# A change to a kernel

A Trainium2 kernel in Tile. Each change is traced through the code before it is run; then its result is given, and at the end why.

## The inputs

From the reference program:

~~~python
D_MODEL = 1024
BATCH = 1
SEQ = 512
DEPTH = 1
CHUNK = 64
Q_BLOCK = 128
A_HEADS = 8
A_HEAD_DIM = D_MODEL // 16
A_WIDTH = A_HEADS * A_HEAD_DIM
POOL_WINDOWS = (2, 4, 8, 16)
POOL_GROUPS = len(POOL_WINDOWS)
POOL_WIDTH = D_MODEL // 4
POOL_GROUP_DIM = POOL_WIDTH // POOL_GROUPS
CONV_WIDTH = D_MODEL // 4
CONV_K = 3
N_BRANCH = 3
MIX_WIDTH = A_WIDTH + POOL_WIDTH + CONV_WIDTH
D_FF = 4 * D_MODEL
RMS_EPS = 1e-6
NEG_INF = -1e30
IN_COLS = 3 * A_WIDTH + A_HEADS + POOL_WIDTH + 3 * CONV_WIDTH + N_BRANCH * D_MODEL
DEPTH_2 = 2
QBLOCK = 128
MAX_STREAM_OFFSET = 4096
D_SSD = D_MODEL
SSD_HEADDIM = 64
SSD_HEADS = D_SSD // SSD_HEADDIM
SSD_GROUPS = 4
D_STATE = 128
SSD_CONV = 4
SSD_CHUNK = CHUNK
D_CONV = D_MODEL
CONF_KERNEL = 31
DIFF_HEADS = 8
DIFF_DK = 64
DIFF_DV = 2 * DIFF_DK
D_ATTN = DIFF_HEADS * DIFF_DV
ROT_DIM = DIFF_DK // 4
ROPE_THETA = 500000.0
EPS = 1e-6
LN_EPS = 1e-5
N_EVEN = (DEPTH_2 + 1) // 2
N_ODD = DEPTH_2 // 2
EVEN_IN = sum(EVEN_SPLITS)
def setup_inputs(seed=0):
    out = dict(first_inputs(seed))
    for name, value in second_inputs(seed + 1).items():
        if name != "x":
            out[name + "_2"] = value
    return out
def setup_inputs(seed=0):
    import zlib
    import numpy as np
    out = dict(_drawn_inputs(seed))
    spreads = {}
    factors = {'g_mix_post': 2.772,
     'g_ff_pre': 2.807,
     'g_ff_post': 2.988,
     'b_f': 64.0,
     'pool_scale': 2.783,
     'a_conv_b_2': 3.073,
     'a_d_skip_2': 3.163,
     'a_dw_b_2': 5.842,
     'a_ln_w_2': 4.495,
     'a_ln_b_2': 8.0,
     'c_q_norm_w_2': 5.778,
     'c_k_norm_w_2': 5.145,
     'c_lq1_2': 4.558,
     'c_lk1_2': 8.0,
     'c_lk2_2': 8.0,
     'c_subln_w_2': 4.233}
    for name, (base, spread) in spreads.items():
        noise = np.random.default_rng([zlib.crc32(name.encode()), seed]).standard_normal(out[name].shape)
        drawn = base * np.exp(spread * noise) if base else spread * noise
        out[name] = __import__('jax').numpy.asarray(drawn.astype(out[name].dtype))
    for name, factor in factors.items():
        out[name] = (out[name] * factor).astype(out[name].dtype)
    return out
~~~

## The kernel

This version passes the check below. Parts that the changes do not touch are left out, as marked.

~~~python
import math
from contextlib import ExitStack
from itertools import chain
import numpy as np
import concourse.bass as bass
import concourse.tile as tile
from concourse import mybir
F32 = mybir.dt.float32
F32R = mybir.dt.float32r
BF16 = mybir.dt.bfloat16
AF = mybir.ActivationFunctionType
ALU = mybir.AluOpType
AX = mybir.AxisListType
P = 128
S = 512
D = 1024
NT = S // P
KB = D // P
NEG = -1e30
RMS_EPS = 1e-6
_COLS = [
    ("c", 8), ("b_ada", 48), ("g_mix_pre", 8), ("g_mix_post", 8), ("g_ff_pre", 8), ("g_ff_post", 8),
    ("pool_scale", 2), ("conv_w", 6), ("a_norm_w", 8), ("a_conv_w", 64), ("a_conv_b", 16), ("a_ssd_norm_w", 8),
    ("a_dw_w", 248), ("a_dw_b", 8), ("a_ln_w", 8), ("a_ln_b", 8), ("c_norm_w", 8), ("c_qn", 1), ("c_kn", 1), ("c_subln_w", 1),
]
_ROWS = [("b_f", 8), ("a_dt_bias", 16), ("a_a_log", 16), ("a_d_skip", 16), ("c_q16", 16), ("c_k16", 16),
         ("c_lq1", 64), ("c_lk1", 64), ("c_lq2", 64), ("c_lk2", 64), ("inv", 8)]
LAM_INIT = 0.8 - 0.6 * math.exp(-0.3 * 1)
C1 = 6.28125
C2 = float(np.float32(0.0019352436065673828))
C3 = 2 * math.pi - C1 - C2
_OFF = {}
_n = 0
for _name, _w in _COLS + _ROWS:
    _OFF[_name] = (_n, _w)
    _n += _w
NCOLS = _n
BACC = dict(dynamic_dma_scratch_size=1024)
MARKS = []
PS_A = {"g": 2, "s": 3, "p": 2, "o": 1}
PS_E = {"g": 2, "p": 2, "o": 2, "c": 2}
SB_A = {"t4": 4, "t2": 6, "ta": 9, "aa": 2}
SB_FF = {"t4": 4, "t2": 14, "aa": 1}
SB_E = {"t4": 3, "tc": 7, "ta": 5, "tk": 4, "u": 3, "tl": 3}
SB_O = {"t4": 2, "t2": 6, "ta": 12, "tk": 2}
NW = 3
TCKW = dict(schedule_with_timeline_sim=True)
class Background:
    def __init__(self):
        self.jobs, self.credit, self.rate = [], 0.0, 0.0
    def add(self, job):
        self.jobs.append(job)
    def keep(self, n):
        while len(self.jobs) > n:
            self.step()
    def step(self):
        if next(self.jobs[0], None) is None:
            self.jobs.pop(0)
    def pump(self, c):
        self.credit += c * self.rate
        while self.credit > 0 and self.jobs:
            self.step()
            self.credit -= 0.66
        self.credit = min(self.credit, 0.0) if not self.jobs else self.credit
BG = Background()
def run(gen):
    for c in gen:
        BG.pump(c)
def fill(gen, want):
    got = 0.0
    while got < want:
        c = next(gen, None)
        if c is None:
            return
        got += c
        BG.pump(c)
def weave(main, filler):
    for want in main:
        fill(filler, want)
class Net:
    def __init__(self, ctx, tc, a):
        self.tc, self.nc, self.a = tc, tc.nc, a
        nc = self.nc
        pool = lambda name, **kw: ctx.enter_context(tc.tile_pool(name=name, bufs=1, **kw))
        self.cp = pool("cp")
        self.wp = pool("wp")
        self.ap = pool("ap")
        self.sm = pool("sm")
        self.dp = pool("dp", space=bass.MemoryType.DRAM)
        self.ctx = ctx
        self.phase_ctx = None
        self.phase(PS_A, SB_A)
        self.setup()
    def mark(self, label):
        ins = self.nc.cur_bb.bb.instructions
        MARKS.append((int(ins[-1].name.split("-")[1]) + 1, label))
    def phase(self, psum, sbuf):
        if self.phase_ctx is not None:
            self.phase_ctx.close()
        self.phase_ctx = self.ctx.enter_context(ExitStack())
        en = self.phase_ctx.enter_context
        self.ps = en(self.tc.tile_pool(name="ps", bufs=1, space=bass.MemoryType.PSUM, reuse_waits="tile"))
        self.tp = en(self.tc.tile_pool(name="tp", bufs=1, reuse_waits="tile"))
        self.psn, self.sbn = psum, sbuf
    def low(self, n=4000):
        return self.tc.high_priority(offset=-n)
    def bank(self, tag="g"):
        return self.ps.tile([P, 512], F32, tag=tag, name=f"ps_{tag}", bufs=self.psn[tag])
    def a8(self, shape, dt=F32, name="a8"):
        return self.ap.tile(shape, dt, tag="a8", name=name, bufs=12)
    def t4(self, shape, dt=F32, name="t4"):
        return self.tp.tile(shape, dt, tag="t4", name=name, bufs=self.sbn["t4"])
    def t2(self, shape, dt=F32, name="t2", tag="t2"):
        return self.tp.tile(shape, dt, tag=tag, name=name, bufs=self.sbn[tag])
    def small(self, n, name, bufs=3):
        return self.sm.tile([P, n], F32, tag=name, name=name, bufs=bufs)
    def col(self, name, i=0, n=1):
        o, w = _OFF[name]
        assert i + n <= w
        return self.cols[:, o + i:o + i + n]
    def setup(self):
        nc, cp = self.nc, self.cp
        self.cols = cp.tile([P, NCOLS], F32, name="cols")
        nc.sync.dma_start(out=self.cols, in_=self.a["cols"])
        kc = cp.tile([P, 2 * P], F32, name="kc")
# ... lines 126 to 128 left out
        self.ones = cp.tile([P, P], F32, name="ones")
        nc.vector.memset(self.ones, 1.0)
        self.neghalf = cp.tile([P, 1], F32, name="neghalf")
        nc.vector.memset(self.neghalf, -0.5)
        self.masks = self.t2([P, 2 * P], name="masks")
        self.ident_bf = cp.tile([P, P], BF16, name="ident_bf")
        self.trineg_bf = cp.tile([P, P], BF16, name="trineg_bf")
        self.segneg_bf = cp.tile([P, P], BF16, name="segneg_bf")
    def setup2(self):
        nc = self.nc
        nc.gpsimd.tensor_copy(out=self.ident_bf, in_=self.ident)
        nc.gpsimd.tensor_copy(out=self.trineg_bf, in_=self.masks[:, 0:P])
        nc.gpsimd.tensor_copy(out=self.segneg_bf, in_=self.masks[:, P:2 * P])
        self.odd_consts()
    def wtile(self, src, nk, ncol, extra=False):
        nc = self.nc
        raw = self.wp.tile([P, nk, ncol], F32, tag="raw", name="raw", bufs=2)
        nc.sync.dma_start(out=raw, in_=src.rearrange("(k p) c -> p k c", p=P))
        if extra:
            hi, lo = (self.a8([P, nk, ncol], F32R, name=n) for n in ("whi_x", "wlo_x"))
        else:
            hi = self.wp.tile([P, nk, ncol], F32R, tag="whi", name="whi", bufs=NW)
            lo = self.wp.tile([P, nk, ncol], F32R, tag="wlo", name="wlo", bufs=NW)
        step = max(1, 1024 // ncol)
        for k0 in range(0, nk, step):
            sl = slice(k0, min(nk, k0 + step))
            self.split(raw[:, sl], hi[:, sl], lo[:, sl])
        return hi, lo
    def split(self, full, hi, lo, pool=False):
        nc = self.nc
        nc.scalar.activation(out=hi, in_=full, func=AF.Copy)
        (nc.gpsimd if pool else nc.vector).tensor_tensor(out=lo, in0=full, in1=hi.bitcast(F32), op=ALU.subtract)
    def mm3(self, out, lh, ll, rh, rl, first, last):
        nc = self.nc
        nc.tensor.matmul(out, lh, rh, start=first, stop=False)
        nc.tensor.matmul(out, lh, rl, start=False, stop=False)
        nc.tensor.matmul(out, ll, rh, start=False, stop=last)
    def gemm_f(self, out, w, c0, act, kbs, t0=0, t1=S, first=True, last=True):
        for n, kb in enumerate(kbs):
            hi, lo = act[0][kb // 4], act[1][kb // 4]
            self.mm3(out, w[0][:, n, c0:c0 + P], w[1][:, n, c0:c0 + P],
                     hi[:, kb % 4, t0:t1], lo[:, kb % 4, t0:t1],
                     first and n == 0, last and n == len(kbs) - 1)
            yield 0.65 * (t1 - t0) / S
    def gemm_t(self, out, ws, act, t, kbs, first=True, last=True):
        for n, kb in enumerate(kbs):
            hi, lo = act[0][kb // 4], act[1][kb // 4]
            wh, wl = ws[n // 4]
            self.mm3(out, hi[:, kb % 4, t * P:(t + 1) * P], lo[:, kb % 4, t * P:(t + 1) * P],
                     wh[:, n % 4], wl[:, n % 4], first and n == 0, last and n == len(kbs) - 1)
            yield 0.65
    def wt2(self, w, c0, base=0, extra=False):
        return [self.wtile(w[base + i * 512:base + (i + 1) * 512, c0:c0 + 512], 4, 512, extra and i == 1) for i in range(2)]
    def act_tiles(self, nk=8, name="h"):
        return ([self.a8([P, 4, S], F32R, name=f"{name}_hi") for _ in range(nk // 4)],
                [self.a8([P, 4, S], F32R, name=f"{name}_lo") for _ in range(nk // 4)])
    def rstd(self, ssq, n, eps=RMS_EPS, w=1):
        nc = self.nc
        ms = self.small(w, f"ms{w}")
        nc.vector.tensor_scalar(out=ms, in0=ssq, scalar1=1.0 / n, scalar2=eps, op0=ALU.mult, op1=ALU.add)
        r = self.small(w, f"rs{w}")
        nc.gpsimd.tensor_tensor(out=r, in0=ms, in1=self.neghalf.to_broadcast([P, w]), op=ALU.pow)
        return r
    def norm_pre(self, x):
        nc = self.nc
        ssq = self.small(1, "ssq")
        junk = self.t2([P, D], BF16, name="junk")
        nc.scalar.activation(out=junk, in_=x, func=AF.Square, accum_out=ssq)
        r = self.rstd(ssq, D)
        xr = self.t4([P, D], name="xr")
        nc.vector.tensor_scalar(out=xr, in0=x, scalar1=r, scalar2=None, op0=ALU.mult)
        return xr
    def norm_post(self, xr, t, scol, bcol, act):
        nc = self.nc
        for h in range(2):
# ... lines 204 to 208 left out
            for f in range(4):
                i = h * 4 + f
                kw = dict(bias=bcol[:, i:i + 1]) if bcol is not None else {}
                nc.scalar.activation(out=full[:, f, :], in_=pt[:, f * P:(f + 1) * P], func=AF.Identity,
                                     scale=scol[:, i:i + 1], **kw)
# ... lines 214 to 229 left out
    def ada_raw(self, j, half, wide=False):
        raw = self.a8([P, 4, 512], name="raw_a") if wide else self.wp.tile([P, 4, 512], F32, tag="raw", name="raw", bufs=2)
        self.nc.sync.dma_start(out=raw, in_=self.a["w_ada"][half * 512:(half + 1) * 512, j * 512:(j + 1) * 512]
                               .rearrange("(k p) c -> p k c", p=P))
        return raw
    def ada_chunk(self, j, wide=False):
        nc = self.nc
        acc = self.t2([P, 512], name="ada", tag="aa")
        for half in range(2):
            raw = self.ada_raw(j, half, wide)
            for k in range(4):
                sc = self.csilu[:, half * 4 + k:half * 4 + k + 1]
                if half == 0 and k == 0:
                    nc.vector.tensor_scalar(out=acc, in0=raw[:, k], scalar1=sc, scalar2=None, op0=ALU.mult)
                else:
                    nc.vector.scalar_tensor_tensor(out=acc, in0=raw[:, k], scalar=sc, in1=acc, op0=ALU.mult, op1=ALU.add)
        self.ada_acc[j] = acc
    def ada_row(self, j):
# ... lines 248 to 256 left out
        nc.scalar.activation(out=row, in_=pr[0:1, :], func=AF.Copy)
        pm = self.bank("p")
        for f in range(4):
            nc.tensor.matmul(pm[:, f:f + 1], row[0:1, f * P:(f + 1) * P], self.ones[0:1, 0:1], start=True, stop=True)
        nc.vector.tensor_tensor(out=self.mod[:, 4 * j:4 * j + 4], in0=pm[:, 0:4], in1=self.col("b_ada", 4 * j, 4), op=ALU.add)
    def ada_fin(self, j):
        nc = self.nc
        acc = self.ada_acc.pop(j)
        pm = self.bank("p")
        for f in range(4):
            nc.tensor.matmul(pm[:, f:f + 1], acc[:, f * P:(f + 1) * P], self.ones[:, 0:1], start=True, stop=True)
        nc.vector.tensor_tensor(out=self.mod[:, 4 * j:4 * j + 4], in0=pm[:, 0:4], in1=self.col("b_ada", 4 * j, 4), op=ALU.add)
    def pre_scale(self, which, g, i=0, n=8):
        s = self.cp.tile([P, n], F32, name=f"sc_{g}_{i}")
        self.nc.vector.scalar_tensor_tensor(out=s, in0=self.mod[:, 8 * which + i:8 * which + i + n], scalar=1.0,
                                            in1=self.col(g, i, n), op0=ALU.add, op1=ALU.mult)
        return s
    def gate_diag(self, which, g):
        nc = self.nc
        s = self.cp.tile([P, 8], F32, name=f"gt_{g}")
        nc.vector.tensor_tensor(out=s, in0=self.mod[:, 8 * which:8 * which + 8], in1=self.col(g, 0, 8), op=ALU.mult)
        dg = self.t4([P, 8, P], name="dg")
        nc.gpsimd.tensor_tensor(out=dg, in0=self.ident.unsqueeze(1).to_broadcast([P, 8, P]),
                                in1=s.unsqueeze(2).to_broadcast([P, 8, P]), op=ALU.mult)
        return dg
    def gate_row(self, dg):
        nc = self.nc
        G = self.t4([P, D], name="G")
        for h in range(2):
            pg = self.bank("p")
            for f in range(4):
                nc.tensor.matmul(pg[:, f * P:(f + 1) * P], self.ones, dg[:, h * 4 + f, :], start=True, stop=True)
            nc.scalar.activation(out=G[:, h * 512:(h + 1) * 512], in_=pg, func=AF.Copy)
        return G
# ... lines 291 to 306 left out
    def block1(self):
# ... lines 308 to 319 left out
        self.csilu = self.cp.tile([P, 8], F32, name="csilu")
        nc.scalar.activation(out=self.csilu, in_=self.col("c", 0, 8), func=AF.Silu)
        self.mod = self.cp.tile([P, 48], F32, name="mod")
# ... lines 323 to 340 left out
        def modulate(hf):
            S_m = self.pre_scale(1, "g_mix_pre", hf * 4, 4)
            for f in range(4):
                full = self.t2([P, S], name="full")
                nc.scalar.activation(out=full, in_=xT[hf][:, f, :], func=AF.Identity, scale=S_m[:, f:f + 1],
                                     bias=self.mod[:, hf * 4 + f:hf * 4 + f + 1])
                self.split(full, h[0][hf][:, f, :], h[1][hf][:, f, :])
# ... lines 348 to 370 left out
        def qk_units(jj):
            for i, base in ((0, 0), (1, 512)):
                w = self.wtile(w_in[:, base + jj * 256:base + (jj + 1) * 256], 8, 256)
                for c in range(2):
                    p = self.bank()
                    yield from self.gemm_f(p, w, c * P, h, all8)
                    nc.scalar.activation(out=qk[i][:, jj * 2 + c, :], in_=p, func=AF.Copy, scale=0.125 if i == 0 else 1.0)
# ... lines 378 to 413 left out
        sel = self.sm.tile([40, 8], F32R, name="sel")
        s32 = self.sm.tile([40, 8], F32, name="s32")
# ... lines 416 to 420 left out
        outs, sg0 = [], []
# ... lines 422 to 425 left out
        for jp in range(4):
# ... lines 427 to 477 left out
        return x1, h2, post
    def gate_units(self, h, sg, jp=0):
        nc, a = self.nc, self.a
        for b in range(3):
# ... lines 482 to 491 left out
    def attention(self, q, k, v, cum, rows, sel, br):
        nc = self.nc
        its = [(j, e, i) for j in range(4) for e in range(2) for i in range(NT)]
        st = {}
        ncb, po, rinv, osb = {}, {}, {}, {}
        def bias(h):
            pn = self.bank("p")
            nc.tensor.matmul(pn, sel[:, h:h + 1].to_broadcast([40, P]), rows[0:40, :], start=True, stop=True)
            ncb[h] = self.t2([P, S], name="ncb", tag="ta")
            nc.scalar.activation(out=ncb[h], in_=pn, func=AF.Copy)
# ... lines 502 to 518 left out
        def transp(n):
            j, e, i = its[n]
            nk = (i + 1) * P
            lg = st[n]
            pt = self.bank("p")
            for b in range(i + 1):
                nc.tensor.transpose(pt[:, b * P:(b + 1) * P], lg[:, b * P:(b + 1) * P], self.ident)
            pT = self.t2([P, S], name="pT", tag="ta")
            nc.scalar.activation(out=pT[:, :nk], in_=pt[:, :nk], func=AF.Copy)
            st[n] = pT
# ... lines 529 to 542 left out
        def finish(j):
            o = osb.pop(j)
            pt = self.bank("p")
            for i in range(NT):
                nc.tensor.transpose(pt[:, i * P:(i + 1) * P], o[:, 2 * i:2 * i + 2, :].rearrange("p a d -> p (a d)"), self.ident)
            self.split(pt, br[0][0][:, j, :], br[1][0][:, j, :])
        N = len(its)
        bias(0)
        yield 1.0
        for m in range(N + 5):
# ... lines 553 to 563 left out
            yield 0.65
    def pool_mixer(self, h, br, outs):
        nc, a = self.nc, self.a
        wp = self.t2([P, 2, P], name="wpool")
# ... lines 568 to 574 left out
        for b in range(2):
# ... lines 576 to 591 left out
            outs.append((b, wp, m, br))
    def pool_out(self, outs):
        nc = self.nc
        for b, wp, m, br in outs:
            yield 0.9
            py = self.bank("p")
            nc.tensor.matmul(py, wp[:, b, :], m, start=True, stop=True)
            full = self.t2([P, S], name="pf")
            nc.scalar.activation(out=full, in_=py, func=AF.Identity, scale=self.col("pool_scale", b))
            self.split(full, br[0][1][:, b, :], br[1][1][:, b, :])
# ... lines 602 to 622 left out
    def feed_forward(self, x1, h2, post):
        nc, a = self.nc, self.a
        NG = 8
        hid = {}
        self.mark("ff")
        def relu2(p, hi, lo):
            r = self.t2([P, S], name="relu")
            nc.scalar.activation(out=r, in_=p, func=AF.Relu)
            nc.vector.tensor_tensor(out=r, in0=r, in1=r, op=ALU.mult)
            self.split(r, hi, lo)
# ... lines 633 to 653 left out
        xd = self.dp.tile([S, D], F32, name="x2d")
# ... lines 655 to 694 left out
    def even(self, xd, ha, anorm):
# ... lines 696 to 698 left out
        zs = {}
        def z_chunk(zc, after=()):
            wz = self.wt2(w, zc * 512)
            z = self.a8([P, NT, 512], name="zs")
            zs[zc] = z
            for t in range(NT):
                p = self.bank()
                yield from self.gemm_t(p, wz, ha, t, all8)
                nc.scalar.activation(out=z[:, t, :], in_=p, func=AF.Silu)
                if t < len(after):
                    after[t]()
        self.mark("z0dt")
        run(z_chunk(0, [lambda: anorm(2), lambda: anorm(3)]))
        self.phase(PS_E, SB_E)
        pd = self.bank("c")
        run(self.gemm_f(pd, self.wtile(w[:, 3072:3200], 8, P), 0, ha, all8))
        dF = self.t2([16, S], name="dt_f", tag="tc")
        nc.scalar.activation(out=dF, in_=pd[0:16, :], func=AF.Copy)
        ssd = self.t2([P, 8, 64], name="ssd", tag="tl")
        sm = lambda n: ssd[:, ("dt", "da", "cs", "ncs", "ecs", "dte", "etot").index(n), :]
        v3 = lambda tl: tl.rearrange("p (t h) -> p t h", t=NT)
        bc = lambda tl: tl.unsqueeze(1).to_broadcast([P, NT, 16])
        hwd = self.col("a_dw_w", 0, 248)
        nc.vector.tensor_scalar(out=hwd, in0=hwd, scalar1=0.5, scalar2=None, op0=ALU.mult)
        cv = [self.a8([P, 4, S], name="cv") for _ in range(2)]
        cvb = lambda j: cv[j // 4][:, j % 4, :]
        ya = self.act_tiles(name="ya")
        ssum = self.t2([P, S], name="lnsum", tag="tl")
        def glu(j):
            wt = self.wtile2([w[:, 4112 + j * P:4112 + (j + 1) * P], w[:, 3088 + j * P:3088 + (j + 1) * P]])
            pg, pv = self.bank(), self.bank()
            yield from self.gemm_f(pg, wt, 0, ha, all8)
            th = self.t2([P, S], name="th", tag="tc")
            nc.scalar.activation(out=th, in_=pg, func=AF.Tanh, scale=0.5)
            yield from self.gemm_f(pv, wt, P, ha, all8)
            BG.keep(2)
            u = self.t2([P, S], name="u", tag="u")
            nc.vector.scalar_tensor_tensor(out=u, in0=th, scalar=1.0, in1=pv, op0=ALU.add, op1=ALU.mult)
            BG.add(long_conv(j, u))
        def long_conv(j, u):
            o = self.bank("c")
            tap = lambda k: hwd[:, k * 8 + j:k * 8 + j + 1]
            nc.scalar.activation(out=o, in_=u, func=AF.Identity, scale=tap(30), bias=self.col("a_dw_b", j))
            for k in range(29, -1, -1):
                sh = 30 - k
                nc.vector.scalar_tensor_tensor(out=o[:, sh:], in0=u[:, :S - sh], scalar=tap(k), in1=o[:, sh:], op0=ALU.mult, op1=ALU.add)
                yield 1
            nc.scalar.activation(out=cvb(j), in_=o, func=AF.Copy)
            if j:
                nc.gpsimd.tensor_tensor(out=ssum, in0=cvb(0) if j == 1 else ssum, in1=cvb(j), op=ALU.add)
        def conv_units(g, outs):
            wx = self.wtile(w[:, 1024 + g * 256:1024 + (g + 1) * 256], 8, 256)
            wbc = self.wtile2([w[:, 2048 + g * P:2048 + (g + 1) * P], w[:, 2560 + g * P:2560 + (g + 1) * P]])
            for wt, c, ci in ((wx, 0, 2 * g), (wx, 1, 2 * g + 1), (wbc, 0, 8 + g), (wbc, 1, 12 + g)):
                p = self.bank()
                yield from self.gemm_f(p, wt, c * P, ha, all8)
                src = self.t2([P, S], name="xbc_in", tag="tc")
                nc.scalar.activation(out=src, in_=p, func=AF.Copy)
                o = self.t2([P, S], name="xbc", tag="tc")
                tap = lambda k: self.col("a_conv_w", k * 16 + ci)
                nc.scalar.activation(out=o, in_=p, func=AF.Identity, scale=tap(3), bias=self.col("a_conv_b", ci))
                for k in (2, 1, 0):
                    sh = 3 - k
                    nc.vector.scalar_tensor_tensor(out=o[:, sh:], in0=src[:, :S - sh], scalar=tap(k), in1=o[:, sh:], op0=ALU.mult, op1=ALU.add)
                nc.scalar.activation(out=o, in_=o, func=AF.Silu)
                outs.append(o)
        def dt_chain():
            pt = self.bank("p")
            for t in range(NT):
                nc.tensor.transpose(pt[:, t * 16:(t + 1) * 16], dF[:, t * P:(t + 1) * P], self.ident[0:16, 0:16])
            dt = sm("dt")
            nc.vector.tensor_tensor(out=v3(dt), in0=v3(pt[:, 0:64]), in1=bc(self.col("a_dt_bias", 0, 16)), op=ALU.add)
            l1 = self.log1p_exp(dt, 64, "tc")
            nc.vector.scalar_tensor_tensor(out=dt, in0=dt, scalar=0.0, in1=l1, op0=ALU.max, op1=ALU.add)
            am = self.small(16, "am", 1)
            nc.scalar.activation(out=am, in_=self.col("a_a_log", 0, 16), func=AF.Exp)
            da = sm("da")
            nc.vector.scalar_tensor_tensor(out=v3(da), in0=v3(dt), scalar=-1.0, in1=bc(am), op0=ALU.mult, op1=ALU.mult)
            yield 15.0
            pc = self.bank("p")
            for t in range(NT):
                sl = slice(t * 16, (t + 1) * 16)
                nc.tensor.matmul(pc[:, sl], self.tri, da[:, sl], start=True, stop=True)
                nc.tensor.matmul(pc[:, 64 + t * 16:80 + t * 16], self.ones, da[:, sl], start=True, stop=True)
            cs, ncs, ecs, dte, etot = sm("cs"), sm("ncs"), sm("ecs"), sm("dte"), sm("etot")
            nc.vector.tensor_copy(out=cs, in_=pc[:, 0:64])
            nc.vector.tensor_scalar(out=ncs, in0=cs, scalar1=-1.0, scalar2=None, op0=ALU.mult)
            nc.vector.tensor_tensor(out=dte, in0=pc[:, 64:128], in1=cs, op=ALU.subtract)
            nc.scalar.activation(out=dte, in_=dte, func=AF.Exp)
            nc.vector.tensor_tensor(out=dte, in0=dte, in1=dt, op=ALU.mult)
            nc.scalar.activation(out=etot, in_=pc[:, 64:128], func=AF.Exp)
            nc.scalar.activation(out=ecs, in_=cs, func=AF.Exp)
            yield 5.0
            pr = self.bank("p")
            for t in range(NT):
                nc.tensor.transpose(pr[0:16, t * P:(t + 1) * P], cs[:, t * 16:(t + 1) * 16], self.ident)
            full = self.t2([16, S], name="csrow_f", tag="tc")
            nc.scalar.activation(out=full, in_=pr[0:16, :], func=AF.Copy)
            nc.gpsimd.memset(rows.bitcast(F32), 0.0)
            nc.scalar.activation(out=rows[0:16], in_=full, func=AF.Copy)
            lo16 = self.t2([16, S], name="csrow_l", tag="tc")
            nc.vector.tensor_tensor(out=lo16, in0=full, in1=rows[0:16].bitcast(F32), op=ALU.subtract)
            nc.scalar.activation(out=rows[32:48], in_=lo16, func=AF.Copy)
        rows = self.t2([48, S], F32R, name="csrow", tag="tl")
        sel = self.sm.tile([48, 16], F32R, name="sel16")
        s32 = self.sm.tile([48, 16], F32, name="s3216")
        nc.sync.dma_start(out=s32, in_=a["sel16"])
        nc.gpsimd.tensor_copy(out=sel, in_=s32)
        def ssd_steps(g, outs, want):
            dt, ncs, ecs, dte, etot = sm("dt"), sm("ncs"), sm("ecs"), sm("dte"), sm("etot")
            x0, x1, bF, cF = outs
            xT = self.t4([P, NT, 256], name="xT")
            for t2 in range(2):
                px = self.bank("p")
                for tt in range(2):
                    t = t2 * 2 + tt
                    for b, xx in enumerate((x0, x1)):
                        nc.tensor.transpose(px[:, tt * 256 + b * P:tt * 256 + (b + 1) * P], xx[:, t * P:(t + 1) * P], self.ident)
                nc.scalar.activation(out=xT[:, t2 * 2:t2 * 2 + 2, :].rearrange("p t n -> p (t n)"), in_=px, func=AF.Copy)
# ... lines 818 to 823 left out
            nc.gpsimd.tensor_tensor(out=h4(xT), in0=h4(xT), in1=self.col("a_d_skip", 4 * g, 4).unsqueeze(1).unsqueeze(3).to_broadcast([P, NT, 4, 64]), op=ALU.mult)
            yield want
            pb = self.bank("p")
            for t in range(NT):
                nc.tensor.transpose(pb[:, t * P:(t + 1) * P], bF[:, t * P:(t + 1) * P], self.ident)
            bT = self.t2([P, NT, P], name="bT", tag="ta")
            nc.scalar.activation(out=bT.rearrange("p t n -> p (t n)"), in_=pb, func=AF.Copy)
            pcb = self.bank("p")
            for c in range(NT):
# ... lines 833 to 836 left out
            def decay(e):
                h = 4 * g + e
                pe = self.bank("p")
                nc.tensor.matmul(pe, sel[:, h:h + 1].to_broadcast([48, P]), rows[0:48, :], start=True, stop=False)
                nc.tensor.matmul(pe, self.ident_bf, self.segneg_bf.unsqueeze(1).to_broadcast([P, NT, P]), start=False, stop=True)
                E = self.t2([P, S], name="E", tag="ta")
                for c in range(NT):
                    nc.scalar.activation(out=E[:, c * P:(c + 1) * P], in_=pe[:, c * P:(c + 1) * P], func=AF.Exp,
                                         bias=ncs[:, c * 16 + h:c * 16 + h + 1])
                nc.gpsimd.tensor_tensor(out=E, in0=E, in1=cb, op=ALU.mult)
                Es[e] = E
            def diag(e):
                E = Es.pop(e)
                for c in range(NT):
                    o = (c % 2) * 256 + e * 64
                    nc.tensor.matmul(pds[c // 2][:, o:o + 64], E[:, c * P:(c + 1) * P], xd[:, c, e * 64:(e + 1) * 64], start=True, stop=True)
# ... lines 853 to 855 left out
            def state(c):
                nonlocal prev
                pst = self.bank("p")
                nc.tensor.matmul(pst[:, 0:256], bT[:, c, :], xds[:, c, :], start=True, stop=True)
                nx = self.t2([P, 256], name="prev", tag="tk")
                if prev is None:
                    nc.scalar.activation(out=nx, in_=pst[:, 0:256], func=AF.Copy)
                else:
                    nc.vector.tensor_tensor(out=r4(nx), in0=r4(prev), in1=hc(etot, c), op=ALU.mult)
                    nc.vector.tensor_tensor(out=nx, in0=nx, in1=pst[:, 0:256], op=ALU.add)
                prev = nx
            def off(c):
                po = self.bank("p")
                nc.tensor.matmul(po[:, 0:256], cF[:, c * P:(c + 1) * P], prev, start=True, stop=True)
                tmp = self.t2([P, 256], name="yo", tag="tk")
                nc.vector.tensor_tensor(out=r4(tmp), in0=r4(po[:, 0:256]), in1=hc(ecs, c), op=ALU.mult)
                nc.vector.tensor_tensor(out=xT[:, c, :], in0=xT[:, c, :], in1=tmp, op=ALU.add)
            decay(0)
            yield want
            pds = [self.bank("o") for _ in range(2)]
            decay(1)
            yield want
            diag(0)
            decay(2)
            yield want
            diag(1)
            decay(3)
            state(0)
            yield want
            diag(2)
            off(1)
            state(1)
            yield want
            diag(3)
            for i in range(2):
                yy = xT[:, 2 * i:2 * i + 2, :].rearrange("p t n -> p (t n)")
                nc.vector.tensor_tensor(out=yy, in0=pds[i], in1=yy, op=ALU.add)
            off(2)
            state(2)
            yield want
            off(3)
            nc.vector.tensor_tensor(out=xT, in0=xT, in1=zs[g // 2][:, :, (g % 2) * 256:(g % 2) * 256 + 256], op=ALU.mult)
            ssq = self.small(4, "ssq4")
            junk = self.t2([P, NT, 256], BF16, name="junk", tag="ta")
            for c in range(NT):
                nc.scalar.activation(out=junk[:, c, :], in_=xT[:, c, :], func=AF.Square, accum_out=ssq[:, c:c + 1])
            r = self.rstd(ssq, 256, w=4)
            for c in range(NT):
                nc.vector.tensor_scalar(out=xT[:, c, :], in0=xT[:, c, :], scalar1=r[:, c:c + 1], scalar2=None, op0=ALU.mult)
            yield 2.5 * want
            for b in range(2):
                pt = self.bank("p")
                for c in range(NT):
                    nc.tensor.transpose(pt[:, c * P:(c + 1) * P], xT[:, c, b * P:(b + 1) * P], self.ident)
                full = self.t2([P, S], name="yf", tag="ta")
                kb = 2 * g + b
                nc.scalar.activation(out=full, in_=pt, func=AF.Copy, scale=self.col("a_ssd_norm_w", kb))
                self.split(full, ya[0][kb // 4][:, kb % 4, :], ya[1][kb // 4][:, kb % 4, :])
        yb = []
        zbs = {}
        def zb_units(jp, kept=None):
            wz = self.wtile(w[:, 5136 + jp * 256:5136 + (jp + 1) * 256], 8, 256)
            for c in range(2):
                j = jp * 2 + c
                p = self.bank()
                yield from self.gemm_f(p, wz, c * P, ha, all8)
                zz = kept[:, j % 4, :] if kept is not None else self.t2([P, S], name="zb", tag="tc")
                nc.scalar.activation(out=zz, in_=p, func=AF.Silu)
                zbs[j] = zz
        def gated(j):
            zz = zbs.pop(j)
            nc.vector.tensor_tensor(out=zz, in0=zz, in1=cvb(j), op=ALU.mult)
            self.split(zz, yb[0][j // 4][:, j % 4, :], yb[1][j // 4][:, j % 4, :])
        wo = a["a_w_out"]
        x2 = []
        pre = {}
        def out_pre():
            ws = self.wt2(wo, 0)
            for t in range(2):
                pre[t] = self.bank()
                yield from self.gemm_t(pre[t], ws, ya, t, range(6), last=False)
            pre["w"] = ws
        self.mark("glu/ssd")
        outs = [[] for _ in range(4)]
        BG.rate = 0.75
        base = chain(glu(0), conv_units(0, outs[0]), glu(1))
        fill(base, 2.0)
        weave(dt_chain(), base)
        run(base)
        base = chain(glu(2), conv_units(1, outs[1]), glu(3))
        weave(ssd_steps(0, outs[0], 4.2), base)
        run(base)
        base = chain(glu(4), conv_units(2, outs[2]), glu(5))
        weave(ssd_steps(1, outs[1], 4.2), base)
        run(base)
        base = chain(glu(6), z_chunk(1), conv_units(3, outs[3]), glu(7))
        weave(ssd_steps(2, outs[2], 5.6), base)
        run(base)
        zk = self.a8([P, 4, S], name="zk")
        base = chain(zb_units(0, zk), zb_units(1, zk), zb_units(2), zb_units(3), out_pre())
        weave(ssd_steps(3, outs[3], 5.2), base)
        run(base)
        BG.keep(0)
        cmean = self.cp.tile([P, P], F32, name="cmean")
        nc.vector.memset(cmean, 1.0 / D)
        def ln_steps():
            yield 7.0
            pm = self.bank("o")
            nc.tensor.matmul(pm, cmean, ssum, start=True, stop=True)
            sqs = self.t2([P, S], name="lnsq", tag="ta")
            for j in range(8):
                nc.vector.tensor_tensor(out=cvb(j), in0=cvb(j), in1=pm, op=ALU.subtract)
                sq = sqs if j == 0 else self.t2([P, S], name="sq", tag="ta")
                nc.scalar.activation(out=sq, in_=cvb(j), func=AF.Square)
                if j:
                    nc.gpsimd.tensor_tensor(out=sqs, in0=sqs, in1=sq, op=ALU.add)
            yield 3 * 5.2
            pv = self.bank("p")
            for t in range(NT):
                nc.tensor.matmul(pv[:, t:t + 1], sqs[:, t * P:(t + 1) * P], cmean[:, 0:1], start=True, stop=True)
            r = self.rstd(pv[:, 0:4], 1, eps=1e-5, w=4)
            dg = self.t2([P, NT, P], name="dgr", tag="ta")
            nc.vector.tensor_tensor(out=dg, in0=self.ident.unsqueeze(1).to_broadcast([P, NT, P]),
                                    in1=r.unsqueeze(2).to_broadcast([P, NT, P]), op=ALU.mult)
            yield 5.2
            pb = self.bank("o")
            for t in range(NT):
                nc.tensor.matmul(pb[:, t * P:(t + 1) * P], self.ones, dg[:, t, :], start=True, stop=True)
            rb = self.t2([P, S], name="rb", tag="ta")
            nc.scalar.activation(out=rb, in_=pb, func=AF.Copy)
            for j in range(8):
                nc.vector.tensor_tensor(out=cvb(j), in0=cvb(j), in1=rb, op=ALU.mult)
                nc.scalar.activation(out=cvb(j), in_=cvb(j), func=AF.Silu, scale=self.col("a_ln_w", j), bias=self.col("a_ln_b", j))
        self.mark("aout1")
        x2.extend(self.a8([P, 2, D], name="x2") for _ in range(2))
        for t in range(NT):
            nc.sync.dma_start(out=x2[t // 2][:, t % 2, :], in_=xd[t * P:(t + 1) * P, :])
        def first_half():
            for n in range(2):
                ws = pre["w"] if n == 0 else self.wt2(wo, 512)
                for t in range(NT):
                    if n == 0 and t < 2:
                        p = pre[t]
                        yield from self.gemm_t(p, [(ws[1][0][:, 2:4], ws[1][1][:, 2:4])], ya, t, (6, 7), first=False)
                    else:
                        p = self.bank()
                        yield from self.gemm_t(p, ws, ya, t, all8)
                    xx = x2[t // 2][:, t % 2, n * 512:(n + 1) * 512]
                    nc.vector.tensor_tensor(out=xx, in0=p, in1=xx, op=ALU.add)
        base = first_half()
        weave(ln_steps(), base)
        run(base)
        yb.extend(self.act_tiles(name="yb"))
        for j in range(8):
            gated(j)
        self.mark("aout2")
        xd3 = self.dp.tile([S, D], F32, name="x3d")
        hc = self.act_tiles(name="hc")
        xr = []
        cnorm = lambda t: self.norm_post(xr[t], t, self.col("c_norm_w", 0, 8), None, hc)
        ws = [self.wt2(wo, n * 512, base=1024, extra=n == 1) for n in range(2)]
        self.phase(PS_A, SB_FF)
        for t in range(NT):
            xx = x2[t // 2][:, t % 2, :]
            for n in range(2):
                p = self.bank("s" if t % 2 else "g")
                run(self.gemm_t(p, ws[n], yb, t, all8))
                nc.vector.tensor_tensor(out=xx[:, n * 512:(n + 1) * 512], in0=p, in1=xx[:, n * 512:(n + 1) * 512], op=ALU.add)
                if t and n == 0:
                    cnorm(t - 1)
            xr.append(self.norm_pre(xx))
            nc.sync.dma_start(out=xd3[t * P:(t + 1) * P, :], in_=xx)
        return xd3, hc, cnorm
    def wtile2(self, srcs):
        nc = self.nc
        raw = self.wp.tile([P, 8, 256], F32, tag="raw", name="raw", bufs=2)
        for i, s in enumerate(srcs):
            nc.sync.dma_start(out=raw[:, :, i * P:(i + 1) * P], in_=s.rearrange("(k p) c -> p k c", p=P))
        hi = self.wp.tile([P, 8, 256], F32R, tag="whi", name="whi", bufs=NW)
        lo = self.wp.tile([P, 8, 256], F32R, tag="wlo", name="wlo", bufs=NW)
        for k0 in range(0, 8, 4):
            self.split(raw[:, k0:k0 + 4], hi[:, k0:k0 + 4], lo[:, k0:k0 + 4], pool=True)
        return hi, lo
    def odd_consts(self):
        nc, a = self.nc, self.a
        cp = self.cp
        pos = self.sm.tile([P, NT], mybir.dt.int32, name="pos")
# ... lines 1043 to 1064 left out
        for nm in ("q", "k"):
# ... lines 1066 to 1068 left out
            cf = cp.tile([P, 4, 32], F32, name=f"rot_{nm}")
            for i, (base, ww) in enumerate(((co, w1), (sn, w2), (co, w2), (sn, w1))):
                nc.vector.tensor_tensor(out=v3(cf[:, i, :]), in0=v3(base), in1=ww, op=ALU.mult)
            self.rot[nm] = cf
# ... lines 1073 to 1087 left out
        self.qneg = cp.tile([1, P], BF16, name="qneg")
        nc.vector.memset(self.qneg, 0.0)
        nc.vector.memset(self.qneg[:, 0:64], NEG)
        self.one_bf = cp.tile([1, 64], BF16, name="one_bf")
        nc.vector.memset(self.one_bf, 1.0)
    def odd(self, xd, hc, cnorm):
# ... lines 1094 to 1097 left out
        QB, KB_, VB, GB = 0, 1024, 2048, 3072
        qkv = {}
        def qk_chunk(nm, base, hf, colscale):
            ws = self.wt2(w, base + hf * 512)
            dst = self.a8([P, 4, S], name=nm)
            qkv[nm, hf] = dst
            cf = self.rot[nm]
            def turn(n, t):
                pt = self.bank("p")
                nf = n.rearrange("p m d -> p (m d)")
                for h in range(4):
                    nc.tensor.transpose(pt[:, h * P:(h + 1) * P], nf[:, h * P:(h + 1) * P], self.ident)
                nc.scalar.activation(out=dst[:, :, t * P:(t + 1) * P], in_=pt.rearrange("p (h q) -> p h q", h=4),
                                     func=AF.Copy, scale=colscale)
            late = []
            for t in range(NT):
                p = self.bank()
                yield from self.gemm_t(p, ws, hc, t, all8)
                n = self.t2([P, 8, 64], name="qn")
                p3 = p.rearrange("p (m d) -> p m d", m=8)
# ... lines 1118 to 1129 left out
                if len(late) > 2:
                    turn(*late.pop(0))
            self.late.extend((turn, x) for x in late)
        self.late = []
        def flush(k=99):
            while self.late and k:
                f, x = self.late.pop(0)
                f(*x)
                k -= 1
        def plain_chunk(base, hf, func, name, after=None):
            ws = self.wt2(w, base + hf * 512)
            dst = self.a8([P, NT, 512], name=name)
            qkv[name, hf] = dst
            for t in range(NT):
                p = self.bank()
                yield from self.gemm_t(p, ws, hc, t, all8)
                nc.scalar.activation(out=dst[:, t, :], in_=p, func=func)
                if after and t == 0:
                    after()
                flush(1)
        def attn(hf, oh, want):
# ... lines 1151 to 1178 left out
            def transp(n):
                hl, i = its[n]
                nk = (i + 1) * P
                pt = self.bank("p")
                for b in range(i + 1):
                    nc.tensor.transpose(pt[:, b * P:(b + 1) * P], st[n][:, b * P:(b + 1) * P], self.ident)
                pT = self.t2([P, S], name="pT", tag="ta")
                nc.scalar.activation(out=pT[:, :nk], in_=pt[:, :nk], func=AF.Copy)
                st[n] = pT
# ... lines 1188 to 1210 left out
            def finish(hl):
                o = osb.pop(hl)
                pt = self.bank("p")
                for i in range(NT):
                    nc.tensor.transpose(pt[:, i * P:(i + 1) * P], o[:, i, :], self.ident)
                full = self.t2([P, S], name="of")
                nc.scalar.activation(out=full, in_=pt, func=AF.Copy, scale=self.subcol)
                self.split(full, oh[0][0][:, hl, :], oh[1][0][:, hl, :])
            N = len(its)
            for m in range(N + 5):
                if m < N:
                    scores(m)
                yield want
                if 0 <= m - 2 < N:
                    transp(m - 2)
                if 0 <= m - 3 < N:
                    values(m - 3)
                if m - 5 >= 0 and (m - 5) % 4 == 3:
                    finish((m - 5) // 4)
                yield want
        kcol = self.col("c_kn")
        self.mark("in0")
        run(plain_chunk(VB, 0, AF.Copy, "v", lambda: cnorm(3)))
        self.phase(PS_A, SB_O)
# ... lines 1235 to 1237 left out
        flush()
        o0 = self.act_tiles(4, name="o0")
        self.mark("at0")
        base = chain(qk_chunk("q", QB, 1, self.qcol), qk_chunk("k", KB_, 1, kcol))
# ... lines 1242 to 1248 left out
        for t in range(NT):
            nc.sync.dma_start(out=x3[t // 2][:, t % 2, :], in_=xd[t * P:(t + 1) * P, :])
        def out_part(act, base, kbs, last):
            for n in range(2):
                ws = [self.wtile(wo[base:base + 512, n * 512:(n + 1) * 512], 4, 512)]
                for t in range(NT):
                    p = self.bank()
                    yield from self.gemm_t(p, ws, act, t, kbs)
                    cl = slice(n * 512, (n + 1) * 512)
                    xx = x3[t // 2][:, t % 2, cl]
                    nc.vector.tensor_tensor(out=xx, in0=p, in1=xx, op=ALU.add)
                    if last:
                        nc.sync.dma_start(out=a["out"][t * P:(t + 1) * P, cl], in_=xx)
        self.mark("at1")
        base = out_part(o0, 0, range(4), False)
# ... lines 1264 to 1272 left out
        def dump(x):
            if not isinstance(x, list):
                return nc.sync.dma_start(out=a["out"], in_=x)
            for t in range(NT):
                nc.sync.dma_start(out=a["out"][t * P:(t + 1) * P, :], in_=x[t // 2][:, t % 2, :])
# ... lines 1278 to 1291 left out
    def put(name, arr):
        o, w = _OFF[name]
        assert arr.shape == (P, w), (name, arr.shape, w)
        cols[:, o:o + w] = arr
# ... lines 1296 to 1332 left out
def kernel(**inputs):
# ... lines 1334 to 1337 left out
    for name, a in layout(inputs).items():
        a = np.ascontiguousarray(a)
        arrays[f"in_{name}"] = a
        args[name] = nc.dram_tensor(f"in_{name}", a.shape, mybir.dt.from_np(a.dtype), kind="ExternalInput").ap()
    args["out"] = nc.dram_tensor("out_0", (S, D), F32, kind="ExternalOutput").ap()
# ... lines 1343 to 1347 left out
~~~

## The check

Each version is built for the chip and then run in the instruction-level simulator with its race detector on. The run must end, and the outputs must be finite and agree with the reference within bounds. A version can fail by a data race, a semaphore race, a deadlock, NaN or inf, wrong values, a read of memory that it has not written, or a refusal by the build. The simulator fills memory that was never written with NaN and refuses most reads of bytes that still belong to an earlier tile. Tile gives a tile its slot at its first write; tiles of one tag take their slots in the order in which the code first writes them, while other ready work may be reordered; a deadlock over slots is found when the kernel is built.

## Change 1, to the kernel above

~~~diff
--- before.py
+++ after.py
@@ -44,6 +44,7 @@
 SB_E = {"t4": 3, "tc": 7, "ta": 5, "tk": 4, "u": 3, "tl": 3}
 SB_O = {"t4": 2, "t2": 6, "ta": 12, "tk": 2}
 NW = 3
+LNAT = 5
 TCKW = dict(schedule_with_timeline_sim=True)
 class Background:
     def __init__(self):
@@ -913,13 +914,13 @@
                 self.split(full, ya[0][kb // 4][:, kb % 4, :], ya[1][kb // 4][:, kb % 4, :])
         yb = []
         zbs = {}
-        def zb_units(jp, kept=None):
+        def zb_units(jp):
             wz = self.wtile(w[:, 5136 + jp * 256:5136 + (jp + 1) * 256], 8, 256)
             for c in range(2):
                 j = jp * 2 + c
                 p = self.bank()
                 yield from self.gemm_f(p, wz, c * P, ha, all8)
-                zz = kept[:, j % 4, :] if kept is not None else self.t2([P, S], name="zb", tag="tc")
+                zz = self.t2([P, S], name="zb", tag="tc" if j < 5 else "u")
                 nc.scalar.activation(out=zz, in_=p, func=AF.Silu)
                 zbs[j] = zz
         def gated(j):
@@ -935,31 +936,9 @@
                 pre[t] = self.bank()
                 yield from self.gemm_t(pre[t], ws, ya, t, range(6), last=False)
             pre["w"] = ws
-        self.mark("glu/ssd")
-        outs = [[] for _ in range(4)]
-        BG.rate = 0.75
-        base = chain(glu(0), conv_units(0, outs[0]), glu(1))
-        fill(base, 2.0)
-        weave(dt_chain(), base)
-        run(base)
-        base = chain(glu(2), conv_units(1, outs[1]), glu(3))
-        weave(ssd_steps(0, outs[0], 4.2), base)
-        run(base)
-        base = chain(glu(4), conv_units(2, outs[2]), glu(5))
-        weave(ssd_steps(1, outs[1], 4.2), base)
-        run(base)
-        base = chain(glu(6), z_chunk(1), conv_units(3, outs[3]), glu(7))
-        weave(ssd_steps(2, outs[2], 5.6), base)
-        run(base)
-        zk = self.a8([P, 4, S], name="zk")
-        base = chain(zb_units(0, zk), zb_units(1, zk), zb_units(2), zb_units(3), out_pre())
-        weave(ssd_steps(3, outs[3], 5.2), base)
-        run(base)
-        BG.keep(0)
         cmean = self.cp.tile([P, P], F32, name="cmean")
         nc.vector.memset(cmean, 1.0 / D)
         def ln_steps():
-            yield 7.0
             pm = self.bank("o")
             nc.tensor.matmul(pm, cmean, ssum, start=True, stop=True)
             sqs = self.t2([P, S], name="lnsq", tag="ta")
@@ -983,9 +962,39 @@
                 nc.tensor.matmul(pb[:, t * P:(t + 1) * P], self.ones, dg[:, t, :], start=True, stop=True)
             rb = self.t2([P, S], name="rb", tag="ta")
             nc.scalar.activation(out=rb, in_=pb, func=AF.Copy)
+            yb.extend(self.act_tiles(name="yb"))
             for j in range(8):
                 nc.vector.tensor_tensor(out=cvb(j), in0=cvb(j), in1=rb, op=ALU.mult)
                 nc.scalar.activation(out=cvb(j), in_=cvb(j), func=AF.Silu, scale=self.col("a_ln_w", j), bias=self.col("a_ln_b", j))
+                gated(j)
+        self.mark("glu/ssd")
+        outs = [[] for _ in range(4)]
+        BG.rate = 0.75
+        base = chain(glu(0), conv_units(0, outs[0]), glu(1))
+        fill(base, 2.0)
+        weave(dt_chain(), base)
+        run(base)
+        base = chain(glu(2), conv_units(1, outs[1]), glu(3))
+        weave(ssd_steps(0, outs[0], 4.2), base)
+        run(base)
+        base = chain(glu(4), conv_units(2, outs[2]), glu(5))
+        weave(ssd_steps(1, outs[1], 4.2), base)
+        run(base)
+        base = chain(glu(6), z_chunk(1), conv_units(3, outs[3]), glu(7))
+        weave(ssd_steps(2, outs[2], 5.6), base)
+        run(base)
+        base = chain(*(zb_units(jp) for jp in range(4)), out_pre())
+        ln = ln_steps()
+        def last_steps():
+            for n, want in enumerate(ssd_steps(3, outs[3], 5.2)):
+                if n == LNAT:
+                    BG.keep(0)
+                    next(ln)
+                yield want
+            yield "end"
+            yield from ln
+        last = last_steps()
+        weave(iter(last.__next__, "end"), base)
         self.mark("aout1")
         x2.extend(self.a8([P, 2, D], name="x2") for _ in range(2))
         for t in range(NT):
@@ -1002,12 +1011,9 @@
                         yield from self.gemm_t(p, ws, ya, t, all8)
                     xx = x2[t // 2][:, t % 2, n * 512:(n + 1) * 512]
                     nc.vector.tensor_tensor(out=xx, in0=p, in1=xx, op=ALU.add)
-        base = first_half()
-        weave(ln_steps(), base)
+        base = chain(base, first_half())
+        weave(last, base)
         run(base)
-        yb.extend(self.act_tiles(name="yb"))
-        for j in range(8):
-            gated(j)
         self.mark("aout2")
         xd3 = self.dp.tile([S, D], F32, name="x3d")
         hc = self.act_tiles(name="hc")
~~~

### Trace

1. Hunks, in order.
   - `LNAT = 5`: a Python constant.
   - `zb_units`: drops `kept`; each `zz` is now a [P,512] F32 tile, tag "tc" (7 slots) for j<5 and "u" (3 slots) for j≥5.
   - The main sequence moves below `ln_steps`; `zk` (an a8 tile) goes; `cmean` is made and filled earlier.
   - `ln_steps` loses `yield 7.0`; it makes `yb` (four a8 tiles) in its last part and calls `gated(j)` there.
   - `last_steps` calls `BG.keep(0)` and `next(ln)` at n==5 of `ssd_steps(3)`, yields "end", then the rest of `ln`.
   - `base` is no longer run out before "aout1"; it is chained with `first_half()`. The later `yb`/`gated` block goes.

2. Yields of `ssd_steps`, with what precedes each:
   - n=0: xT work.
   - n=1: decay(0).
   - n=2: `pds`, decay(1).
   - n=3: diag(0), decay(2).
   - n=4: diag(1), decay(3), state(0).
   - n=5: diag(2), off(1), state(1).
   - n=6: diag(3), the `yy` adds, off(2), state(2).
   - n=7: 2.5*want.

   Lines 818–823, 833–836 and 853–855 are left out, so a yield there cannot be excluded by sight. The printed wants sum to 9.5*5.2 = 49.4. The base is eight GEMMs of 5.2 plus 12*0.65 = 7.8, also 49.4. The match supports the count without hidden yields.

3. Does the split of `last` keep all the work? `iter(last.__next__, "end")` stops at the string; floats never equal it. The first weave thus includes the final yf splits of `ssd_steps(3)`. `next(ln)` runs up to `yield 3 * 5.2` and its value is dropped. The second weave resumes after `yield "end"`: pv, dgr, `yield 5.2`, then the last part. Nothing is skipped or repeated.

4. Is `ssum` complete when the pm matmul is traced? All eight `BG.add(long_conv(j, u))` calls lie in bases that `run(base)` finished. `BG.keep(0)` then steps every job to its end, including `tensor_tensor(out=ssum, ... in1=cvb(j))`. `next(ln)` follows. All eight `cvb(j)` copies are thus written before `cvb(j) - pm`, and Tile orders the accesses.

5. PSUM tag "o" has 2 slots. At n==5 both `pds` are live: diag(3) and `in0=pds[i]` are traced after. `pm = self.bank("o")` is a third tile. Can this lock? The pm matmul needs a `pds` slot, released by `yy`. `yy` needs diag(3), hence E(3), xd and xT. E(3) is first written in decay(3), before n=4's yield, so it stands ahead of `lnsq` in tag "ta". diag(3) writes existing banks and makes no tile. No input of `yy` depends on pm or on a tile after it, and other ready work may pass the waiting matmul. The chain is pm ← yy ← diag(3) ← E(3), without a return edge.

6. Tag "ta", 5 slots, after n==5. New order: E(3), lnsq, sq for j=1..7, junk, yf, yf, dgr, rb. bT is last read in state(2), which needs "p" and "tk" only. E(3) goes with diag(3). Each sq goes after its Pool add. `lnsq` plus one rotating sq need two slots; junk waits for the sq writes, which wait for pm, which waits for `yy`, traced before junk. After that sqs holds one slot while junk and the yf tiles use the others. The chain is acyclic on the printed lines; hidden tiles such as cb belong to decay and are consumed by decay(3).

7. Tag "tc", 7 slots. At the last block the four xbc tiles are live, leaving three for zb0–zb2. x0 and x1 go after the px transposes, which are traced before the first fill; bF goes by n=1; only cF lasts to off(3). zb0–zb4 plus cF are 6 of 7. No later "tc" tile appears, so holding five until `gated` blocks nobody.

8. Tag "u", 3 slots: zb5–zb7 follow u5–u7. Before n==5 there are five fills of 5.2, each 8 yields (9 if rounding falls short), so 40 to 45 yields. The zb5 activation comes only when the generator is resumed after yield 48. `BG.keep(0)` has therefore traced every reader of u5–u7 first. Three zb tiles fit three slots until gated.

9. Does `zbs.pop(j)` find every key? The first weave supplies at least 49.4 units, and zb7 is traced just past 41.6. The second weave adds another fill before `gated`. zb7 is present, under the same key.

10. Tag a8, 12 slots: ha 4, cv 2, ya 4, zs 2. x2 takes two and yb four, six in all. zs[0] frees after `ssd_steps(1)`, zs[1] after the zs multiply of `ssd_steps(3)`, ha after the zb7 GEMM. Those six arrive without reading x2 or yb. Does the x2 DMA block the sync queue ahead of a weight needed for the release? All zb `wtile` loads are traced before "aout1", so they stand ahead of it in the code, which makes such a block unlikely. Later, cv and ya cover `whi_x`, `wlo_x` and hc, again six.

11. `out_pre` holds both "g" banks of `pre[0]`, `pre[1]`. `first_half` is traced after out_pre, so `pre["w"]` exists when its body runs, and its first two trips consume those banks. It reads ya blocks 6 and 7, whose splits were traced in the first weave. The groups resume with `first=False` in their own banks; the Trainium skill's PSUM page says such a matmul adds where its column bits are set, which the first six blocks did. No other matmul starts a group in those banks while they are held.

12. In the ln tail, `cvb` is normalised, activated, multiplied into zz, and split to yb; yb is allocated before gated uses it and all eight j are written. The operands are SBUF, so the unchanged engines are legal. `pv` and `pb` take "p" and "o" after the earlier tiles have been consumed. `cmean` is memset before its matmuls, only earlier.

13. Weighing: no missing writer, lost step or slot cycle appears. The riskiest new access is the pm matmul in tag "o" while `pds` are live; it is closed by E(3) being written in decay(3) before n==5, so `yy` can proceed without pm. The remaining doubt is hidden yields, which the 49.4 balance argues against. The forecast is a pass.

Verdict before the run: it passes the check (chance of passing: 86 in 100).

### Result

The version deadlocked.

~~~text
DeadlockException: Deadlock detected!
Tile x2_8547 (needed by I-8550, InstDMACopy from kernel.py::1001) is waiting for a slot of tag 'a8' of pool 'ap' (bufs=12); all of that tag's slots are held by cv_6049, cv_6050, ha_hi_3370, ha_hi_3371, ha_lo_3372, ha_lo_3373, x2_8546, ya_hi_6051, ya_hi_6052, ya_lo_6053, ya_lo_6054, zs_7515.
Tile whi_8484 (needed by I-8486, InstActivation from kernel.py::160) is waiting for a slot of tag 'whi' (without tag= or offset=, a tile's tag is its name) of pool 'wp' (bufs=3); all of that tag's slots are held by whi_8241, whi_8394, whi_8476.
Tile raw_8688 (needed by I-8689, InstDMACopy from kernel.py::147) is waiting for a slot of tag 'raw' (without tag= or offset=, a tile's tag is its name) of pool 'wp' (bufs=2); all of that tag's slots are held by raw_8482, raw_8680.
Tile ps_o_8314 (needed by I-8315, InstMatmult from kernel.py::943) is waiting for a slot of tag 'o' of pool 'ps' (bufs=2); all of that tag's slots are held by ps_o_8119, ps_o_8120.
If the tiles on a line above must be live at the same time, raise bufs= for their tag or give some of them another tag.
  line 1349, in kernel: with tile.TileContext(nc, **TCKW) as tc:
~~~

## Trying a fix

The 'o' line names `ps_o_8314`, the `pm` of `ln_steps`; both slots hold `pds`, `ps_o_8119` and `ps_o_8120`. `LNAT = 5` traces `pm` before diag(3) and the `yy` adds, the last readers of `pds`. Step 5 lets diag(3) pass the waiting matmul. The message argues against that: `whi_8241` fits `zb_units(2)`, whose zb5 GEMM is traced after `pm` and needs nothing from it, yet that slot stays held. The 'g' banks are not listed. Later matmuls thus seem to queue behind `pm`, diag(3) among them. The 'whi', 'raw' and 'a8' waits likely follow, through the stalled zb, `out_pre` and `ssd_steps(3)` work. A repair must trace `pm` after `yy`. All eight PSUM banks of `PS_E` are taken, so no third "o" bank fits.

~~~diff
--- before.py
+++ after.py
@@ -45,5 +45,5 @@
 SB_O = {"t4": 2, "t2": 6, "ta": 12, "tk": 2}
 NW = 3
-LNAT = 5
+LNAT = 6
 TCKW = dict(schedule_with_timeline_sim=True)
 class Background:
~~~

At n==6, diag(3), both `yy` adds and state(2) are already traced, so the slot for `pm` depends only on earlier work. `BG.keep(0)` comes one fill later: zb5 may then be traced first, but the background rate should have finished the job of u5 by then, leaving it a "u" slot. In "ta", E(3) and bT are past their last reads. The remaining risk is a hidden second lock in the a8 or weight tiles. Chance of passing: 88 in 100.

The patched version passed the check.

The run confirms that the patched version builds and passes the check; it was not run on a chip. It cures the fault for the check: `pm` now comes after the work that frees its bank. That a waiting matmul holds back later ones remains an inference. The try's "last readers of `pds`" is wrong for diag(3), which writes them; only `yy` reads. Its "must trace `pm` after `yy`" is too strict: `pm` could instead take a bank of tag "c", whose earlier tiles are last read by work that is traced by the end of `BG.keep(0)`. Tracing diag(3) and `yy` before the n==5 yield would also put the readers first. The second alternative was not run. The yield numbers that the try uses rest on the balance of step 2, because lines 818–823, 833–836 and 853–855 are left out.

## Why change 1 failed

The check gives the rule: a tile takes its slot at its first write, and tiles of one tag are first written in code order. A request for a full tag therefore needs the work that frees a slot to be able to go first. Before the change, `run(base)` followed a weave that had run `ssd_steps(3)` to its end, and only then was `ln_steps` woven. The readers of both "o" banks thus stood ahead of the new request.

On a chip. The build stops while the instructions are being ordered, so no program exists and nothing reaches a chip.

The trace in hindsight. Step 5 went wrong. It found the exact place, "`pds` are live", with `pm = self.bank("o")` as a third tile, then closed it with "other ready work may pass the waiting matmul". The check says only that other ready work may be reordered. Nothing cited promises that a later TensorE matmul passes one that already waits for a slot. E(3) being written in decay(3) shows that diag(3)'s input is early; it does not put diag(3) or `yy` before the `pm` matmul.

Step 13 rested the pass on the same closing. Step 10's claim that ha frees after the zb7 GEMM assumed that TensorE reaches that GEMM; the message shows all four ha tiles still held. Step 6 called the "ta" chain acyclic on the same ground: its links "E(3) goes with diag(3)" and `pm` waiting for `yy` both need diag(3) to get past the waiting matmul.

The count of yields in step 2 was not the cause. The patched version keeps that weave and moves the request by one yield.

To carry over. When a change moves a tile request earlier in a weave, check whether the tag's slots are all held by tiles whose releasing instructions, or the instructions that those wait for, are written later, especially on the engine of the waiting instruction. Do not close such a case by assuming that the scheduler will let those instructions pass the waiting one.
